# A change to a kernel

A Trainium2 kernel in Tile for eight cores. Each change is traced through the code before it is run; then its result is given, and at the end why.

## The inputs

From the reference program:

~~~python
D_MODEL = 1024
BATCH = 1
SEQ = 512
DEPTH = 2
GRID_W = 64
CTX_LEN = 256
N_BRANCH = 3
BRANCH_W = D_MODEL // 2
CONV_K = 31
DN_HEADS = 4
DN_HEAD_K = BRANCH_W // DN_HEADS
DN_HEAD_V = BRANCH_W // DN_HEADS
DN_CHUNK = 64
SHORT_K = 3
DA_HEADS = 4
DA_HEAD = BRANCH_W // (2 * DA_HEADS)
ROPE_BASE = 10000.0
Q_BLOCK = 128
RMS_EPS = 1e-6
LN_EPS = 1e-5
IN_WIDTHS = (BRANCH_W, BRANCH_W, BRANCH_W,
             BRANCH_W, BRANCH_W, BRANCH_W, BRANCH_W,
             2 * DN_HEADS, 2 * DN_HEADS,
             BRANCH_W, BRANCH_W, BRANCH_W, BRANCH_W,
             N_BRANCH * D_MODEL)
IN_SPLITS = tuple(sum(IN_WIDTHS[:i + 1]) for i in range(len(IN_WIDTHS) - 1))
N_IN = sum(IN_WIDTHS)
kernel_name = 'hybrid_conv_deltanet_diffattn_prefix_dit'
_drawn_inputs = setup_float32
def setup_float32(seed: int = 0) -> dict:
    key = jax.random.key(0)
    ks = jax.random.split(key, 24)
    f32 = jnp.float32
    nrm = lambda k, shape, s: jax.random.normal(k, shape, f32) * s
    dt = jnp.exp(jax.random.uniform(ks[11], (DEPTH, 2, DN_HEADS), f32, math.log(0.001), math.log(0.1)))
    return {
        'x': nrm(ks[0], (BATCH, SEQ, D_MODEL), 1.0),
        'c': nrm(ks[1], (BATCH, D_MODEL), 1.0),
        'ctx': nrm(ks[2], (BATCH, CTX_LEN, D_MODEL), 1.0),
        'c_ctx': nrm(ks[3], (D_MODEL,), 1.0),
        'w_ada': nrm(ks[4], (DEPTH, D_MODEL, 3 * D_MODEL), 0.5 * D_MODEL ** -0.5),
        'b_ada': nrm(ks[5], (DEPTH, 3 * D_MODEL), 0.01),
        'norm_g': 1.0 + nrm(ks[6], (DEPTH, D_MODEL), 0.02),
        'w_in': nrm(ks[7], (DEPTH, D_MODEL, N_IN), D_MODEL ** -0.5),
        'conv_w': nrm(ks[8], (DEPTH, CONV_K, BRANCH_W), CONV_K ** -0.5),
        'conv_b': nrm(ks[9], (DEPTH, BRANCH_W), 0.01),
        'conv_ln_g': 1.0 + nrm(ks[10], (DEPTH, BRANCH_W), 0.02),
        'conv_ln_b': nrm(ks[12], (DEPTH, BRANCH_W), 0.01),
        'dn_conv_w': nrm(ks[13], (DEPTH, SHORT_K, 3 * BRANCH_W), SHORT_K ** -0.5),
        'dn_a_log': jnp.log(jax.random.uniform(ks[14], (DEPTH, 2, DN_HEADS), f32, 1.0, 16.0)),
        'dn_dt_bias': dt + jnp.log(-jnp.expm1(-dt)),
        'dn_norm_g': 1.0 + nrm(ks[15], (DEPTH, DN_HEAD_V), 0.02),
        'da_q_norm_g': 1.0 + nrm(ks[16], (DEPTH, DA_HEAD), 0.02),
        'da_k_norm_g': 1.0 + nrm(ks[17], (DEPTH, DA_HEAD), 0.02),
        'da_lambda': nrm(ks[18], (DEPTH, 4, DA_HEAD), 0.1),
        'da_subln_g': 1.0 + nrm(ks[19], (DEPTH, 2 * DA_HEAD), 0.02),
        'w_branch': nrm(ks[20], (DEPTH, N_BRANCH, BRANCH_W, D_MODEL), BRANCH_W ** -0.5),
        'w_out': nrm(ks[21], (DEPTH, D_MODEL, D_MODEL), D_MODEL ** -0.5),
    }
def setup_float32(seed=0):
    import zlib
    import numpy as np
    out = dict(_drawn_inputs(seed))
    spreads = {}
    factors = {'b_ada': 5.97,
     'norm_g': 8.0,
     'conv_b': 8.0,
     'conv_ln_g': 8.0,
     'conv_ln_b': 8.0,
     'dn_norm_g': 8.0,
     'da_q_norm_g': 8.0,
     'da_k_norm_g': 8.0,
     'da_lambda': 4.456,
     'da_subln_g': 8.0}
    for name, (base, spread) in spreads.items():
        noise = np.random.default_rng([zlib.crc32(name.encode()), seed]).standard_normal(out[name].shape)
        drawn = base * np.exp(spread * noise) if base else spread * noise
        out[name] = jnp.asarray(drawn.astype(out[name].dtype))
    for name, factor in factors.items():
        out[name] = (out[name] * factor).astype(out[name].dtype)
    return out
def setup_inputs():
    return {k: jnp.asarray(v).astype(jnp.bfloat16) for k, v in setup_float32(0).items()}
~~~

## The kernel

This version passes the check below. Parts that the changes do not touch are left out, as marked.

~~~python
import math
import ml_dtypes
import numpy as np
import concourse.bass as bass
import concourse.tile as tile
from concourse import mybir
AF = mybir.ActivationFunctionType
ALU = mybir.AluOpType
F32 = mybir.dt.float32
BF = mybir.dt.bfloat16
H = mybir.dt.float16
I32 = mybir.dt.int32
LN2 = math.log(2.0)
P = 128
GROUP = [list(range(8))]
EPS = 1e-6
LN_EPS = 1e-5
BIG = -1.0e9
GS = ((0, 2, 256), (2, 4, 512))
PADOFF = (0, 258)
def input_shard_spec():
    ax = ("core_a", "core_b", "hbm")
    return {
        "x": (None, ax, None),
        "ctx": (None, ax, None),
        "w_ada": (None, None, ax),
        "b_ada": (None, ax),
    }
# ... lines 29 to 69 left out
def kernel(tc, ins, outs):
# ... lines 71 to 81 left out
    with st:
        cp = st.enter_context(tc.sbuf_pool(name="const", bufs=1))
        wp = st.enter_context(tc.sbuf_pool(name="weights", bufs=1))
        ap = st.enter_context(tc.sbuf_pool(name="acts", bufs=1))
        sp = st.enter_context(tc.sbuf_pool(name="small", bufs=2))
        pp = st.enter_context(tc.psum_pool(name="ps", bufs=2))
        def psum(name):
            return pp.tile([P, 512], F32, name=name, tag="ps")
        def psum2(name):
            return pp.tile([P, 512], F32, name=name, tag="pq")
        def psumb(name):
            return pp.tile([P, 512], F32, name=name, tag="po", bufs=2)
        def psumc(name):
            return pp.tile([P, 512], F32, name=name, tag="pc", bufs=2)
        def psum_bf(name, dt=BF):
            return pp.tile([P, 1024], dt, name=name, tag="pq")
        V, A, G = nc.vector, nc.scalar, nc.gpsimd
        xin = ap.tile([96, 1024], BF, name="xin", tag="e1")
        vr = cp.tile([38, P], BF, name="vr")
        cb = cp.tile([P, cb_np.shape[1]], BF, name="cb")
        wada0 = ap.tile([P, 8, 384], BF, name="wada0", tag="pT1")
# ... lines 103 to 116 left out
        def gated(dmas, after):
            for i in dmas:
                tc.add_manual_dep(
                    i.ins, after.ins.name,
                    mybir.DependencyInfo(mybir.DependencyClass.Sync, mybir.DependencyReason.DATA), reason="load later",
                )
        def load_win(l, names, d):
# ... lines 124 to 135 left out
            for name in names:
                ncols = sum(n for _, n in parts[name])
                t = wp.tile([P, 8, ncols], BF, name=f"w{name}{l}", tag=f"w{name}")
# ... lines 139 to 148 left out
        W = [{}, {}]
        load_win(0, ["dk"], W[0])
        dirc = cp.tile([P, 384], BF, name="dircs")
        nc.sync.dma_start(out=dirc[:], in_=dirc_d[bass.ds(sdir * 128, 128), :])
        tri, capP, capA = dirc[:, 0:128], dirc[:, 128:256], dirc[:, 256:384]
        pr1 = cp.tile([22, P], BF, name="pr1")
# ... lines 155 to 158 left out
        alog = cp.tile([P, 2, 16], BF, name="alog")
# ... lines 160 to 162 left out
        pr2 = cp.tile([100, 64], BF, name="pr2")
# ... lines 164 to 172 left out
        rope = cp.tile([P, 1024], F32, name="ropec")
        lamt = ap.tile([P, 2, 4, 64], BF, name="lamt", tag="oar")
        wada1 = [ap.tile([P, 4, 384], BF, name=f"wada1{i}", tag=("UW", "czr")[i]) for i in range(2)]
        def load_rest():
            ds_ = [nc.sync.dma_start(out=lamt[:], in_=ins["da_lambda"][:, :, :].flatten().partition_broadcast(P).rearrange("p (l a c) -> p l a c", l=2, a=4))]
            ds_ += load_win(0, ["dq", "dv", "qk"], W[0])
            ds_.append(nc.sync.dma_start(out=rope[:], in_=cs_d[:, :]))
            ds_ += load_win(0, ["av", "z", "vg", "ga"], W[0])
            for i in range(2):
                ds_.append(nc.sync.dma_start(out=wada1[i][:], in_=ins["w_ada"][1, 512 * i : 512 * i + 512].rearrange("(k p) n -> p k n", p=P)))
            return ds_
        def load_merge(l, after=None):
            d = {}
            dmas = []
            for n, nm in ((0, "wbc"), (2, "wba"), (1, "wbd")):
                t = wp.tile([P, 4, 1024], BF, name=f"{nm}{l}", tag=nm)
                dmas.append(nc.sync.dma_start(out=t[:], in_=ins["w_branch"][l, n].rearrange("(k p) n -> p k n", p=P)))
                d[nm] = t
            t = wp.tile([P, 8, 1024], BF, name=f"wo{l}", tag="wo")
# ... lines 192 to 196 left out
        warm = cp.tile([1, 1], F32, name="warm")
        V.memset(warm[:], 0.0)
        A.activation(warm[:], warm[:], AF.Exp)
        identf = cp.tile([P, P], F32, name="identf")
        V.tensor_copy(identf[:], ident)
        onesf = cp.tile([P, P], F32, name="onesf")
        G.memset(onesf[:], 1.0)
        ones = cp.tile([P, P], BF, name="ones")
        G.memset(ones[:], 1.0)
        ones_h = cp.tile([P, P], BF, name="ones_h")
        G.memset(ones_h[:], 1.0 / 128)
        ones_c = cp.tile([64, 64], BF, name="ones_c")
        G.memset(ones_c[:], 1.0 / 512)
        def rsq(dst, src, scale, eps, name, final=None):
            p, w = src.shape[0], src.shape[1]
            xv = sp.tile([p, w], F32, name=f"rx{name}", bufs=1)
            iv = sp.tile([p, w], I32, name=f"ri{name}", bufs=1)
            V.tensor_scalar(xv[:], src, scale, eps, ALU.mult, ALU.add)
            V.tensor_scalar(iv[:], xv[:].bitcast(I32), 1, None, ALU.logical_shift_right)
            V.tensor_scalar(dst.bitcast(I32), iv[:], -1, 0x5F3759DF, ALU.mult, ALU.add)
            t = iv[:].bitcast(F32)
            for it in range(2):
                V.tensor_tensor(t, dst, dst, ALU.mult)
                V.scalar_tensor_tensor(t, t, -0.5, xv[:], ALU.mult, ALU.mult)
                V.scalar_tensor_tensor(final if it == 1 and final is not None else dst, t, 1.5, dst, ALU.add, ALU.mult)
        def ln_refine(dst, w, n, name):
            e = sp.tile([P, n], F32, name=f"le{name}")
            d = sp.tile([P, n], F32, name=f"ld{name}")
            A.activation(e[:], dst, AF.Exp)
            V.tensor_tensor(d[:], w, e[:], ALU.add)
            V.reciprocal(d[:], d[:])
            V.tensor_tensor(e[:], w, e[:], ALU.subtract)
            V.tensor_tensor(e[:], e[:], d[:], ALU.mult)
            V.scalar_tensor_tensor(dst, e[:], 2.0, dst, ALU.mult, ALU.add)
        ps_v0 = psum_bf("ps_vr")
        nc.tensor.transpose(ps_v0[:, 0:38], vr[:], ident[0:38, 0:38])
        vc = cp.tile([P, 38], F32, name="vc")
# ... lines 234 to 237 left out
        cth = cp.tile([P, 2, 8], F32, name="cth")
        A.activation(cth[:], cvec, AF.Tanh, scale=0.5)
        cs = cp.tile([P, 2, 8], F32, name="cs")
        V.scalar_tensor_tensor(cs[:], cth[:], 1.0, cvec, ALU.add, ALU.mult)
        csb = cp.tile([P, 8, 4], H, name="csb")
# ... lines 243 to 246 left out
        def adaln(l, wsl):
            ps_a = psumc(f"ps_ada{l}")
            for j in range(3):
                o = j * 4
                for k in range(8):
                    nc.tensor.matmul(ps_a[:, o : o + 4], wsl(k, j), csb[:, k, :], start=k == 0, stop=k == 7)
            ada_s = cp.tile([P, 3, 2], F32, name=f"ada_s{l}")
            pav = ps_a[:, 0:12].rearrange("p (j w) -> p j w", j=3)
            V.tensor_tensor(ada_s[:], pav[:, :, 0:2], bada[:, l].unsqueeze(2).to_broadcast([P, 3, 2]), ALU.add)
            V.tensor_tensor(ada_s[:], pav[:, :, 2:4], ada_s[:], ALU.add)
            ada_r = cp.tile([P, 8, 6], F32, name=f"ada_r{l}")
            with tc.collective(replica_groups=GROUP, shared_outs=[ada_r[:]], sems=1) as cc:
                inc = cc.remote_dma_broadcast_einops(
                    ada_r[:], ada_s[:].rearrange("p j v -> p (j v)"), remote_sem=cc.sems[0], repeat="R p f -> S p R f"
                )
                cc.wait_inc(cc.sems[0], inc, acquire=[ada_r[:]])
            ada = cp.tile([P, 2, 24], F32, name=f"ada{l}")
            V.tensor_copy(
                ada[:].rearrange("p v (r j) -> p v r j", r=8), ada_r[:].rearrange("p r (j v) -> p v r j", j=3)
            )
            hA = cp.tile([P, 2, 8], F32, name=f"hA{l}")
            for v in range(2):
                V.scalar_tensor_tensor(hA[:, v, :], ada[:, v, 8:16], 1.0, normg[:, l], ALU.add, ALU.mult)
            return ada, hA
        ADA = [adaln(0, lambda k, j: wada0[:, k, j * 128 : (j + 1) * 128])]
        xres = cp.tile([96, 1024], F32, name="xres")
        G.tensor_copy(xres[:], xin[:])
        ss = cp.tile([96, 4], F32, name="ss")
        for half in range(2):
            junk = sp.tile([96, 512], BF, name="junk", bufs=1)
            A.activation(junk[:], xin[:, half * 512 : half * 512 + 512], AF.Square, accum_out=ss[:, half : half + 1])
        def params():
# ... lines 279 to 287 left out
            V.tensor_copy(cvbf[0:64, :], ps1[0:64, 98:100])
            V.tensor_copy(cvbf[64:128, :], ps1[0:64, 98:100])
            V.tensor_copy(lng[:].rearrange("p a l r -> p (a l r)"), ps1[0:64, 100:132])
            cwv = ps1[0:64, 32:94].rearrange("p (l k) -> p l k", l=2)
            for ei, eo, k0, n_, p0 in ((0, 0, 0, 16, 0), (1, 0, 1, 15, 0), (0, 1, 1, 15, 1), (1, 1, 0, 16, 0)):
                V.tensor_copy(cw[64 * ei : 64 * ei + 64, :, eo, p0 : p0 + n_], cwv[:, :, k0 : k0 + 2 * n_ - 1 : 2])
# ... lines 294 to 298 left out
        def lambdas():
            lamp = ap.tile([P, 4, 64], F32, name="lamp", tag="rb")
            lams = cp.tile([P, 4], F32, name="lams")
            lt = lamt[:].rearrange("p l (a b) c -> p (l a) b c", b=2)
            V.tensor_tensor(lamp[:], lt[:, :, 0, :], lt[:, :, 1, :], ALU.mult)
            V.tensor_reduce(lams[:], lamp[:], mybir.AxisListType.X, ALU.add)
            A.activation(lams[:], lams[:], AF.Exp)
            for l in range(2):
                V.tensor_tensor(neglam[:, l : l + 1], lams[:, 2 * l + 1 : 2 * l + 2], lams[:, 2 * l : 2 * l + 1], ALU.subtract)
                V.tensor_scalar(neglam[:, l : l + 1], neglam[:, l : l + 1], -lam_init[l], None, ALU.add)
        lam_init = [0.8 - 0.6 * math.exp(-0.3 * l) for l in range(2)]
        dnw = cp.tile([P, 18], BF, name="dnw")
        ogf = cp.tile([P, 2, 2], F32, name="ogf")
        qkgf = cp.tile([P, 2], F32, name="qkgf")
        cvbf = cp.tile([P, 2], F32, name="cvbf")
        lng = cp.tile([64, 2, 2, 8], BF, name="lng")
        cw = cp.tile([P, 2, 2, 16], BF, name="cw")
        G.memset(cw[:], 0.0)
        dtb = cp.tile([P, 2], F32, name="dtb")
        nega = cp.tile([P, 2], F32, name="nega")
        neglam = cp.tile([P, 2], F32, name="neglam")
        ident16 = cp.tile([P, P], H, name="ident16")
        rotf = cp.tile([P, P], F32, name="rotf")
        trif = cp.tile([P, P], F32, name="trif")
        def build_diag(l):
            dgs = cp.tile([P, 9, P], BF, name=f"dgs{l}", tag="dgs")
            dgc = cp.tile([P, 16, 128], BF, name=f"dgc{l}", tag="dgc")
# ... lines 326 to 339 left out
        ak = cp.tile([65, 768], H, name="ak")
        G.memset(ak[64:65, :], 64.0)
        pads = []
        for nm in ("k", "q", "v"):
            t = cp.tile([P, 772], H, name=f"pad_{nm}")
# ... lines 345 to 347 left out
        cpad = cp.tile([P, 256 + 512 + 64], H, name="cpad")
        G.memset(cpad[:], 0.0)
        Wb = W
        for l in range(2):
# ... lines 352 to 355 left out
            t0 = 32 if last else 0
            def tv(g):
                return slice(64, 96) if g == 0 else slice(0, 64)
            ada, hA = ADA[l]
            V.tensor_tensor(ss[:, 2:3], ss[:, 0:1], ss[:, 1:2], ALU.add)
            rx = sp.tile([96, 1], F32, name="rx")
            rsq(rx[:], ss[:, 2:3], 1.0 / 1024, EPS, "x")
            TN = (32, 64)
            hs = [[ap.tile([P, 4, TN[g]], H, name=f"hs{i}{g}") for g in range(2)] for i in range(2)]
            hT = [[ap.tile([P, 4, 8, TN[g]], H, name=f"hT{i}{g}") for g in range(2)] for i in range(2)]
            with tc.collective(replica_groups=GROUP, shared_outs=[t[:] for tt in hT for t in tt], sems=4) as cc:
                for i in range(2):
                    xsl = slice(512 * i, 512 * i + 512)
                    xn = ap.tile([96, 512], F32, name=f"xn{i}", tag=("t1", "t2")[i])
# ... lines 370 to 378 left out
                    for g in (1, 0):
                        v = 1 - g
                        hm = sp.tile([P, 4, TN[g]], F32, name=f"hm{g}", bufs=1)
# ... lines 382 to 398 left out
            def hmov(g, k):
                return hT[k // 4][g][:, k % 4].rearrange("p r t -> p (r t)")
            def proj(w, m0, m1, g, name, alloc=psum):
                if gate_mm[0] is not None:
                    with tc.issue_after(gate_mm[0].ins):
                        return proj_(w, m0, m1, g, name, alloc)
                return proj_(w, m0, m1, g, name, alloc)
            def proj_(w, m0, m1, g, name, alloc):
                ps = alloc(name)
                n = GS[g][2]
                for k in range(8):
                    first_mm = nc.tensor.matmul(
                        ps[0 : m1 - m0, 0:n], w[:, k, m0:m1], hmov(g, k), start=k == 0, stop=k == 7
                    )
                    mm_log.append(first_mm)
                return ps
            qkvT = {}
            cz_ps = {}
            bd = ap.tile([P, 768], F32, name="bd")
# ... lines 418 to 420 left out
            def dproj(nm, idx, g):
                if nm == "cz":
                    return proj(Wl["cz"], 0, 66, g, "ps_cz")
                return proj(Wl["d" + nm], 0, 128, g, f"ps_d{nm}")
            def dconv(nm, idx, g, ps):
                c0, nch, n = GS[g]
                if nm == "cz":
                    A.copy(bd[64:66, c0 * 128 : c0 * 128 + n], ps[64:66, 0:n])
                    if g in xg:
                        th = sp.tile([P, 512], H, name="th")
                        A.activation(th[0:64, 0:n], ps[0:64, 0:n], AF.Tanh, scale=0.5)
                        V.scalar_tensor_tensor(
                            czs[:, :, 1, tv(g)],
                            th[0:64, 0:n].rearrange("p (r t) -> p r t", r=8), 1.0,
                            ps[0:64, 0:n].rearrange("p (r t) -> p r t", r=8), ALU.add, ALU.mult,
                        )
                    return
                if nm not in qkvT:
                    qkvT[nm] = ap.tile([P, 768], H, name=f"d{nm}T")
# ... lines 440 to 448 left out
                th = sp.tile([P, 512], H, name="th")
                A.activation(th[:, 0:n], ps2[:, 0:n], AF.Tanh, scale=0.5)
                V.scalar_tensor_tensor(o[:, c0 * 128 : c0 * 128 + n], th[:, 0:n], 1.0, ps2[:, 0:n], ALU.add, ALU.mult)
            czs = ap.tile([64, 8, 2, tk], H, name=f"czs{l}", tag="czs")
            czr = ap.tile([64, 8, 2, tk], H, name=f"czr{l}", tag="czr")
# ... lines 454 to 478 left out
            sqk = ap.tile([P, 768], BF, name="sqk", tag="sqk")
            V.tensor_tensor(sqk[:], kT[:], kT[:], ALU.mult)
            sqq = ap.tile([P, 768], BF, name="sqq", tag="sqq")
# ... lines 482 to 491 left out
            zz = sp.tile([P, 2, 6], F32, name="zz")
# ... lines 493 to 495 left out
            az_ = sp.tile([P, 2, 6], F32, name="az_")
            V.scalar_tensor_tensor(az_[:], zz[:], -1.0, zz[:], ALU.mult, ALU.max)
            uu = sp.tile([P, 12], F32, name="uu")
            A.activation(uu[:], az_[:].rearrange("p a b -> p (a b)"), AF.Exp, scale=-1.0)
            wl = sp.tile([P, 24], F32, name="wl")
            yl = sp.tile([P, 24], F32, name="yl")
# ... lines 502 to 517 left out
            spl = sp.tile([P, 2, 6], F32, name="spl")
            V.scalar_tensor_tensor(spl[:], zz[:], 0.0, az_, ALU.max, ALU.add)
            gr = sp.tile([P, 3, 6], F32, name="gr")
# ... lines 521 to 523 left out
            grh = sp.tile([P, 3, 6], BF, name="grh")
            V.tensor_copy(grh[:], gr[:])
            grl = sp.tile([P, 3, 6], BF, name="grl")
# ... lines 527 to 530 left out
            cum = sp.tile([P, 2, 6], F32, name="cum")
            V.tensor_copy(cum[:], ps_cu[:, 0:12].rearrange("p (a c) -> p a c", a=2))
            colb = sp.tile([P, 6], F32, name="colb")
            V.scalar_tensor_tensor(colb[:], lr[:, 0:6], -0.5, cum[:, 0, :], ALU.mult, ALU.subtract)
            ex = sp.tile([P, 4, 6], F32, name="ex")
# ... lines 536 to 539 left out
            exs = sp.tile([P, 4, 6], F32, name="exs")
            A.activation(exs[:], ex[:], AF.Exp)
            UT = ap.tile([P, 6, P], H, name="UT", tag="UT")
            PT = ap.tile([P, 6, P], H, name="PT", tag="PT")
            qe = ap.tile([P, 768], H, name="qe", tag="qe")
            VK = ap.tile([P, 6, 256], H, name="VK", tag="xr")
            Kd = ap.tile([P, 6, P], H, name="Kd", tag="Kd")
# ... lines 547 to 559 left out
            for g in (0, 1):
# ... lines 561 to 563 left out
                dAe = ap.tile([P, 4, P], F32, name="dAe", tag="dA")
# ... lines 565 to 576 left out
                if g in xg:
                    ps_r1 = rows(g, 1, "ps_r1")
                    e1 = ap.tile([P, 512], F32, name="e1", tag="e1")
                    A.activation(e1[:, 0:n], ps_r1[:, 0:n], AF.Exp)
                    dP = ap.tile([P, 4, P], F32, name="dP")
# ... lines 582 to 585 left out
                    dPe = ap.tile([P, 4, P], F32, name="dPe", tag="dA")
# ... lines 587 to 597 left out
                for ci in range(nch):
                    cs_ = slice((c0 + ci) * 128, (c0 + ci + 1) * 128)
                    nc.tensor.transpose(ps_kt[:, ci * 128 : (ci + 1) * 128], kT[:, cs_], ident16[:])
                    nc.tensor.transpose(ps_vt[:, ci * 128 : (ci + 1) * 128], vT[:, cs_], ident16[:])
                def scale(o, ps, r):
                    V.tensor_tensor(
                        o,
                        ps[:, 0:n].rearrange("p (c i) -> p c i", c=nch),
                        exs[:, r, c0 : c0 + nch].unsqueeze(2).to_broadcast([P, nch, P]),
                        ALU.mult,
                    )
# ... lines 609 to 613 left out
            NT = [None] * 3
            for lv in range(7):
                for g in (1, 2, 0):
# ... lines 617 to 624 left out
                    if lv == 0:
                        new = sp.tile([P, 2, 2, P], H, name=f"NT{g}")
# ... lines 627 to 630 left out
                    Z = sp.tile([P, 2, P], H, name=f"Z{g}", bufs=1)
# ... lines 632 to 641 left out
                    new = sp.tile([P, 2, 2, P], H, name=f"NT{g}")
# ... lines 643 to 646 left out
            UW = ap.tile([P, 6, 256], H, name="UW", tag="UW")
            Mpos = ap.tile([P, 6, P], H, name="Mpos", tag="dkT")
            Bpos = ap.tile([P, 6, P], F32, name="Bpos", tag="e1")
            Qg = ap.tile([P, 6, P], H, name="Qg", tag="sqq")
            def pos(c):
                return sdir * (1 - 2 * c) + c if c < 2 else sdir * (7 - 2 * c) + c
            for c2 in range(3):
                ps_u = psum("ps_u")
                for e in range(2):
                    c = 2 * c2 + e
                    N_ = NT[c2][:, 0, e]
# ... lines 658 to 685 left out
            Spos = ap.tile([P, 6, P], H, name="Spos", tag="sqk")
            Snat = ap.tile([P, 6, P], H, name="Snat", tag="dvT")
            G.memset(Snat[:], 0.0)
            def chunkof(p):
                return pos(p)
# ... lines 691 to 697 left out
            ods = ap.tile([P, 8, tk], H, name=f"ods{l}", tag="qe")
            odr = ap.tile([P, 8, tk], H, name=f"odr{l}", tag="odr")
# ... lines 700 to 710 left out
            aq = ap.tile([65, 768], H, name="aq")
            av = ap.tile([P, 6, P], H, name="av")
            ps_as = psumb("ps_as")
            sqa = ap.tile([P, 768], BF, name="sqa")
            qkraw = ap.tile([P, 768], F32, name="qkraw")
# ... lines 716 to 723 left out
            ra = sp.tile([P, 12], F32, name="ra")
            rsq(ra[:], ps_as[:, 0:12], 1.0 / 64, EPS, "a")
            rah = sp.tile([P, 12], BF, name="rah")
            V.tensor_copy(rah[:], ra[:])
            ral = sp.tile([P, 12], BF, name="ral")
            V.tensor_tensor(ral[:], ra[:], rah[:], ALU.subtract)
            for g in (0, 1):
# ... lines 731 to 744 left out
                else:
                    xgn = ap.tile([P, 512], F32, name="xgn", tag="rb")
# ... lines 747 to 749 left out
                    t1 = ap.tile([P, 512], F32, name="t1")
                    G.tensor_tensor(t1[:], xgn[:], rope[:, 0:512], ALU.mult)
                    t2 = ap.tile([P, 512], F32, name="t2")
# ... lines 753 to 762 left out
            oas = ap.tile([P, 8, tk], H, name=f"oas{l}", tag="dqT")
            oar = ap.tile([P, 8, tk], H, name=f"oar{l}", tag="oar")
            for g in xg:
                c0, nch, n = GS[g]
                kgs = [0] if g == 0 else [0, 1]
                mx = sp.tile([P, 2, 4], F32, name="mx")
# ... lines 769 to 775 left out
                nm = sp.tile([P, 4], BF, name="nm")
                if g == 1:
                    mm = sp.tile([P, 4], F32, name="mm")
# ... lines 779 to 787 left out
                pT = ap.tile([P, nk, n], H, name=f"pT{g}", tag=f"pT{g}")
# ... lines 789 to 801 left out
                rs = sp.tile([P, 4], H, name="rs")
                with nc.allow_low_precision("normalizer rounded like its product"):
                    V.reciprocal(rs[:, 0:nch], ps_su[:, 0:nch])
                ps_rb = psumb("ps_rb")
                for ci in range(nch):
                    o = ps_rb[:, ci * 128 : (ci + 1) * 128]
                    nc.tensor.matmul(o, rs[:, ci : ci + 1].to_broadcast([P, P]), ident16[:], start=True, stop=True)
                rb = ap.tile([P, 512], F32, name="rb", tag="rb")
                A.copy(rb[:, 0:n], ps_rb[:, 0:n])
                V.tensor_tensor(
                    oas[:, :, tv(g)],
                    ps_av[:, 0:n].rearrange("p (r t) -> p r t", r=8),
                    rb[:, 0:n].rearrange("p (r t) -> p r t", r=8), ALU.mult,
                )
            zs = ap.tile([P, 8, tk], H, name=f"zs{l}", tag="zs")
            zr = ap.tile([P, 8, tk], H, name=f"zr{l}", tag="zr")
            for g in xg[::-1]:
                c0, nch, n = GS[g]
                ps = proj(Wl["z"], 0, 128, g, "ps_z_", psumc)
                th = sp.tile([P, 512], H, name="thc")
# ... lines 822 to 827 left out
            for g in xg[::-1]:
                c0, nch, n = GS[g]
                ps = proj(Wl["vg"], 0, 128, g, "ps_vg", psumc)
                th = sp.tile([P, 512], H, name="thc")
# ... lines 832 to 835 left out
            for g in xg[::-1]:
# ... lines 837 to 842 left out
                for e in range(2):
                    A.activation(
                        czs[:, :, 0, tv(g)][:, :, e::2], ps_cv[64 * e : 64 * e + 64, 0 : n // 2].rearrange("p (r t) -> p r t", r=8),
                        AF.Identity, bias=cvbf[64 * e : 64 * e + 64, l : l + 1],
                    )
            def a2a(pairs):
                with tc.collective(replica_groups=GROUP, shared_outs=[o[:] for o, _, _ in pairs], sems=len(pairs)) as cc:
                    for i, (o, s_, pat) in enumerate(pairs):
                        inc = cc.remote_dma_broadcast_einops(o[:], s_[:], remote_sem=cc.sems[i], rearrange=pat)
                        cc.wait_inc(cc.sems[i], inc, acquire=[o[:]])
            marks = {}
            def branch(y, w, alloc, name):
                po = ap.tile([P, 8, tk], H, name=f"{name}{l}", tag={"pc": "pc", "pa": "UT", "pd": "Kd"}[name])
                for half in range(2):
                    ps = alloc("ps_br")
                    for d4 in range(4):
                        dt_ = half * 4 + d4
                        for k in range(4):
                            marks["b" + name] = nc.tensor.matmul(
                                ps[:, d4 * tk : (d4 + 1) * tk], Wl[w][:, k, dt_ * 128 : (dt_ + 1) * 128], y[:, k, :],
                                start=k == 0, stop=k == 3,
                            )
                    A.copy(po[:, half * 4 : half * 4 + 4].rearrange("p d t -> p (d t)"), ps[:, 0 : 4 * tk])
                return po
            def headnorm(o, zog, name, alloc):
                sq = ap.tile([P, 4, tk], BF, name=f"sqh{name}{l}", tag="sqh")
                V.tensor_tensor(sq[:], o[:], o[:], ALU.mult)
                ps = alloc("ps_hn")
                for h in range(4):
                    hn_mm = nc.tensor.matmul(ps[0:tk, h : h + 1], sq[:, h, :], ones_h[:, 0:1], start=True, stop=True)
                marks[name] = hn_mm
                V.tensor_tensor(o[:], o[:], zog[:], ALU.mult)
                rf = sp.tile([tk, 4], F32, name=f"rf{tk}")
                r_ = sp.tile([tk, 4], H, name=f"rh{tk}")
                rsq(rf[:], ps[0:tk, 0:4], 1.0, EPS, f"h{tk}", final=r_[:])
                ps2 = alloc("ps_hr")
                for h in range(4):
                    nc.tensor.matmul(
                        ps2[:, h * tk : (h + 1) * tk], r_[:, h : h + 1].to_broadcast([tk, P]), ident16[0:tk, 0:tk], start=True, stop=True
                    )
                y = ap.tile([P, 4, tk], H, name=f"{name}{l}", tag=name)
                V.tensor_tensor(y[:], o[:], ps2[:, 0 : 4 * tk].rearrange("p (h t) -> p h t", h=4), ALU.mult)
                return y
            if l == 0:
                ADA.append(adaln(1, lambda k, j: wada1[k // 4][:, k % 4, j * 128 : (j + 1) * 128]))
# ... lines 888 to 890 left out
            for zi in range(2):
                t = ap.tile([P, 4, tk], H, name=f"zog{zi}{l}", tag=f"zog{zi}")
# ... lines 893 to 895 left out
            ps_mu = psumc("ps_mu")
            for r in range(8):
                nc.tensor.matmul(ps_mu[0:64, 0:tk], ones_c[:], czr[:, r, 0, :], start=r == 0, stop=r == 7)
            xc = ap.tile([64, 8, tk], H, name=f"xc{l}", tag="mb")
            V.tensor_tensor(xc[:], czr[:, :, 0, :], ps_mu[0:64, 0:tk].unsqueeze(1).to_broadcast([64, 8, tk]), ALU.subtract)
            sqc = ap.tile([64, 8, tk], BF, name=f"sqc{l}", tag="sqa")
            A.activation(sqc[:], xc[:], AF.Square)
            ps_var = psumc("ps_var")
            for r in range(8):
                nc.tensor.matmul(ps_var[0:64, 0:tk], ones_c[:], sqc[:, r, :], start=r == 0, stop=r == 7)
            rv = sp.tile([64, 96], F32, name="rv", bufs=1)
            rsq(rv[:, 0:tk], ps_var[0:64, 0:tk], 1.0, LN_EPS, f"v{tk}")
            cy = ap.tile([64, 8, tk], F32, name=f"cy{l}", tag="bd")
            V.tensor_tensor(cy[:], xc[:], rv[:, 0:tk].unsqueeze(1).to_broadcast([64, 8, tk]), ALU.mult)
            V.tensor_tensor(cy[:], cy[:], lng[:, 0, l, :].unsqueeze(2).to_broadcast([64, 8, tk]), ALU.mult)
            V.tensor_tensor(cy[:], cy[:], lng[:, 1, l, :].unsqueeze(2).to_broadcast([64, 8, tk]), ALU.add)
            ct = ap.tile([64, 8, tk], H, name=f"ct{l}", tag="mb")
            A.activation(ct[:], cy[:], AF.Tanh, scale=0.5)
            V.scalar_tensor_tensor(cy[:], ct[:], 1.0, cy[:], ALU.add, ALU.mult)
            yc = ap.tile([P, 4, tk], H, name=f"yc{l}", tag="yc")
            for e in range(2):
                V.scalar_tensor_tensor(
                    yc[64 * e : 64 * e + 64], cy[:].rearrange("p (h s) t -> p h s t", s=2)[:, :, e, :], 0.25,
                    czr[:].rearrange("p (h s) a t -> p h s a t", s=2)[:, :, e, 1, :], ALU.mult, ALU.mult,
                )
# ... lines 921 to 923 left out
            od = ap.tile([P, 4, tk], F32, name=f"od{l}", tag="dP")
# ... lines 925 to 927 left out
            a2a(((oar, oas, "R p S t -> S p R t"),))
            oav = oar[:].rearrange("p (h s) t -> p h s t", s=2)
            oa = ap.tile([P, 4, tk], F32, name=f"oa{l}", tag="dA")
# ... lines 931 to 933 left out
            gl = ap.tile([P, 8, 96], H, name=f"gl{l}", tag="gl")
            A.activation(gl[:, :, 0:64], ada[:, 0, 16:24].unsqueeze(2).to_broadcast([P, 8, 64]), AF.Copy, scale=0.5)
            A.activation(gl[:, :, 64:96], ada[:, 1, 16:24].unsqueeze(2).to_broadcast([P, 8, 32]), AF.Copy, scale=0.5)
            gatT = ap.tile([96, 1024], F32, name=f"gatT{l}", tag="gatT")
# ... lines 938 to 943 left out
            def gates(js):
                pairs = []
                for j in js:
                    gate_mm[0] = (ods_mm, marks["bpd"], marks["yd"])[j]
                    gs = ap.tile([P, 8, tk], H, name=f"gs{j}{l}", tag=(f"gs{j}", "PT", "gs2")[j])
                    gr[j] = ap.tile([P, 8, tk], H, name=f"gr{j}{l}", tag=f"gr{j}")
                    for g in xg[::-1]:
                        n = GS[g][2]
                        ps = proj(Wl["ga"], 128 * j, 128 * j + 128, g, "ps_ga", psum2)
                        A.activation(gs[:, :, tv(g)], ps[:, 0:n].rearrange("p (r t) -> p r t", r=8), AF.Tanh, scale=0.5)
                    pairs.append((gr[j], gs, "R p S t -> S p R t"))
                a2a(pairs)
            gates((0, 2))
            m = ap.tile([P, 8, tk], H, name=f"m{l}", tag="qkraw")
            V.scalar_tensor_tensor(m[:], gr[0][:], 1.0, pc[:], ALU.add, ALU.mult)
            V.scalar_tensor_tensor(pa[:], gr[2][:], 1.0, pa[:], ALU.add, ALU.mult)
            V.tensor_tensor(m[:], m[:], pa[:], ALU.add)
            gates((1,))
            mb = ap.tile([P, 8, tk], H, name=f"mb{l}", tag="mb")
            for half in range(2):
                hh = slice(4 * half, 4 * half + 4)
                V.scalar_tensor_tensor(pd[:, hh], gr[1][:, hh], 1.0, pd[:, hh], ALU.add, ALU.mult)
                V.tensor_tensor(mb[:, hh], m[:, hh], pd[:, hh], ALU.add)
# ... lines 967 to 972 left out
            if last:
                xo = ap.tile([64, 1024], BF, name="xo", tag="rb")
            for half in range(2):
                cols = slice(half * 512, half * 512 + 512)
                tmp = ap.tile([96, 512], F32, name=f"tmp{l}{half}", tag=("t1", "t2")[half])
# ... lines 978 to 980 left out
                else:
                    V.tensor_tensor(xres[:, cols], xres[:, cols], tmp[:], ALU.add)
                    junk = sp.tile([96, 512], BF, name="junk", bufs=1)
                    A.activation(junk[:], xres[:, cols], AF.Square, accum_out=ss[:, half : half + 1])
        xall = wp.tile([64, 8, 1024], BF, name="xall", tag="wo")
# ... lines 986 to 990 left out
~~~

## The check

Each version is built for the chip and then run in the instruction-level simulator with its race detector on. The run must end, and the outputs must be finite and agree with the reference within bounds. A version can fail by a data race, a semaphore race, a deadlock, NaN or inf, wrong values, a read of memory that it has not written, or a refusal by the build. The simulator fills memory that was never written with NaN and refuses most reads of bytes that still belong to an earlier tile. Tile gives a tile its slot at its first write; tiles of one tag take their slots in the order in which the code first writes them, while other ready work may be reordered; a deadlock over slots is found when the kernel is built.

## Change 1, to the kernel above

~~~diff
--- before.py
+++ after.py
@@ -16,6 +16,7 @@
 EPS = 1e-6
 LN_EPS = 1e-5
 BIG = -1.0e9
+RS_C2, RS_B, RS_A, RS_MAGIC = 0.1507669062096281, -3.2899232491135417, 4.86530448411514, float(0x5F360000)
 GS = ((0, 2, 256), (2, 4, 512))
 PADOFF = (0, 258)
 def input_shard_spec():
@@ -205,20 +206,20 @@
         G.memset(ones[:], 1.0)
         ones_h = cp.tile([P, P], BF, name="ones_h")
         G.memset(ones_h[:], 1.0 / 128)
-        ones_c = cp.tile([64, 64], BF, name="ones_c")
-        G.memset(ones_c[:], 1.0 / 512)
+        ones_c = cp.tile([P, P], BF, name="ones_c")
+        G.memset(ones_c[:], 0.0)
+        for e in range(2):
+            G.memset(ones_c[64 * e : 64 * e + 64, 64 * e : 64 * e + 64], 1.0 / 512)
         def rsq(dst, src, scale, eps, name, final=None):
             p, w = src.shape[0], src.shape[1]
             xv = sp.tile([p, w], F32, name=f"rx{name}", bufs=1)
-            iv = sp.tile([p, w], I32, name=f"ri{name}", bufs=1)
-            V.tensor_scalar(xv[:], src, scale, eps, ALU.mult, ALU.add)
-            V.tensor_scalar(iv[:], xv[:].bitcast(I32), 1, None, ALU.logical_shift_right)
-            V.tensor_scalar(dst.bitcast(I32), iv[:], -1, 0x5F3759DF, ALU.mult, ALU.add)
-            t = iv[:].bitcast(F32)
-            for it in range(2):
-                V.tensor_tensor(t, dst, dst, ALU.mult)
-                V.scalar_tensor_tensor(t, t, -0.5, xv[:], ALU.mult, ALU.mult)
-                V.scalar_tensor_tensor(final if it == 1 and final is not None else dst, t, 1.5, dst, ALU.add, ALU.mult)
+            t = sp.tile([p, w], F32, name=f"ri{name}", bufs=1)
+            V.tensor_scalar(xv[:], src, scale * RS_C2, eps * RS_C2, ALU.mult, ALU.add)
+            V.tensor_scalar(dst.bitcast(I32), xv[:].bitcast(I32), -0.5, RS_MAGIC, ALU.mult, ALU.add)
+            V.tensor_tensor(t[:], dst, dst, ALU.mult)
+            V.tensor_tensor(t[:], t[:], xv[:], ALU.mult)
+            V.scalar_tensor_tensor(t[:], t[:], RS_B, t[:], ALU.add, ALU.mult)
+            V.scalar_tensor_tensor(final if final is not None else dst, t[:], RS_A, dst, ALU.add, ALU.mult)
         def ln_refine(dst, w, n, name):
             e = sp.tile([P, n], F32, name=f"le{name}")
             d = sp.tile([P, n], F32, name=f"ld{name}")
@@ -254,6 +255,8 @@
             pav = ps_a[:, 0:12].rearrange("p (j w) -> p j w", j=3)
             V.tensor_tensor(ada_s[:], pav[:, :, 0:2], bada[:, l].unsqueeze(2).to_broadcast([P, 3, 2]), ALU.add)
             V.tensor_tensor(ada_s[:], pav[:, :, 2:4], ada_s[:], ALU.add)
+            return ada_s
+        def adaln_x(l, ada_s):
             ada_r = cp.tile([P, 8, 6], F32, name=f"ada_r{l}")
             with tc.collective(replica_groups=GROUP, shared_outs=[ada_r[:]], sems=1) as cc:
                 inc = cc.remote_dma_broadcast_einops(
@@ -268,7 +271,7 @@
             for v in range(2):
                 V.scalar_tensor_tensor(hA[:, v, :], ada[:, v, 8:16], 1.0, normg[:, l], ALU.add, ALU.mult)
             return ada, hA
-        ADA = [adaln(0, lambda k, j: wada0[:, k, j * 128 : (j + 1) * 128])]
+        ADA = [adaln_x(0, adaln(0, lambda k, j: wada0[:, k, j * 128 : (j + 1) * 128]))]
         xres = cp.tile([96, 1024], F32, name="xres")
         G.tensor_copy(xres[:], xin[:])
         ss = cp.tile([96, 4], F32, name="ss")
@@ -287,7 +290,8 @@
             V.tensor_copy(qkgf[64:128, :], ps1[0:64, 96:98])
             V.tensor_copy(cvbf[0:64, :], ps1[0:64, 98:100])
             V.tensor_copy(cvbf[64:128, :], ps1[0:64, 98:100])
-            V.tensor_copy(lng[:].rearrange("p a l r -> p (a l r)"), ps1[0:64, 100:132])
+            for e in range(2):
+                V.tensor_copy(lng[64 * e : 64 * e + 64].rearrange("p a l r -> p (a l r)"), ps1[0:64, 100:132])
             cwv = ps1[0:64, 32:94].rearrange("p (l k) -> p l k", l=2)
             for ei, eo, k0, n_, p0 in ((0, 0, 0, 16, 0), (1, 0, 1, 15, 0), (0, 1, 1, 15, 1), (1, 1, 0, 16, 0)):
                 V.tensor_copy(cw[64 * ei : 64 * ei + 64, :, eo, p0 : p0 + n_], cwv[:, :, k0 : k0 + 2 * n_ - 1 : 2])
@@ -311,7 +315,7 @@
         ogf = cp.tile([P, 2, 2], F32, name="ogf")
         qkgf = cp.tile([P, 2], F32, name="qkgf")
         cvbf = cp.tile([P, 2], F32, name="cvbf")
-        lng = cp.tile([64, 2, 2, 8], BF, name="lng")
+        lng = cp.tile([P, 2, 2, 8], BF, name="lng")
         cw = cp.tile([P, 2, 2, 16], BF, name="cw")
         G.memset(cw[:], 0.0)
         dtb = cp.tile([P, 2], F32, name="dtb")
@@ -356,6 +360,8 @@
             t0 = 32 if last else 0
             def tv(g):
                 return slice(64, 96) if g == 0 else slice(0, 64)
+            def tvh(g):
+                return slice(32, 48) if g == 0 else slice(0, 32)
             ada, hA = ADA[l]
             V.tensor_tensor(ss[:, 2:3], ss[:, 0:1], ss[:, 1:2], ALU.add)
             rx = sp.tile([96, 1], F32, name="rx")
@@ -429,11 +435,12 @@
                     if g in xg:
                         th = sp.tile([P, 512], H, name="th")
                         A.activation(th[0:64, 0:n], ps[0:64, 0:n], AF.Tanh, scale=0.5)
-                        V.scalar_tensor_tensor(
-                            czs[:, :, 1, tv(g)],
-                            th[0:64, 0:n].rearrange("p (r t) -> p r t", r=8), 1.0,
-                            ps[0:64, 0:n].rearrange("p (r t) -> p r t", r=8), ALU.add, ALU.mult,
-                        )
+                        for e in range(2):
+                            V.scalar_tensor_tensor(
+                                czs[64 * e : 64 * e + 64, :, 1, tvh(g)],
+                                th[0:64, e:n:2].rearrange("p (r t) -> p r t", r=8), 1.0,
+                                ps[0:64, e:n:2].rearrange("p (r t) -> p r t", r=8), ALU.add, ALU.mult,
+                            )
                     return
                 if nm not in qkvT:
                     qkvT[nm] = ap.tile([P, 768], H, name=f"d{nm}T")
@@ -449,8 +456,8 @@
                 th = sp.tile([P, 512], H, name="th")
                 A.activation(th[:, 0:n], ps2[:, 0:n], AF.Tanh, scale=0.5)
                 V.scalar_tensor_tensor(o[:, c0 * 128 : c0 * 128 + n], th[:, 0:n], 1.0, ps2[:, 0:n], ALU.add, ALU.mult)
-            czs = ap.tile([64, 8, 2, tk], H, name=f"czs{l}", tag="czs")
-            czr = ap.tile([64, 8, 2, tk], H, name=f"czr{l}", tag="czr")
+            czs = ap.tile([P, 8, 2, tk // 2], H, name=f"czs{l}", tag="czs")
+            czr = ap.tile([P, 8, 2, tk // 2], H, name=f"czr{l}", tag="czr")
             pend = []
             for u in units:
                 if u[0] == "v" and u[2] == 1:
@@ -799,20 +806,23 @@
                         nc.tensor.matmul(
                             ps_su[:, ci : ci + 1], pT[:, kt, ci * 128 : (ci + 1) * 128], ones[:, 0:1], start=kt == 0, stop=kt == nk - 1
                         )
-                rs = sp.tile([P, 4], H, name="rs")
-                with nc.allow_low_precision("normalizer rounded like its product"):
-                    V.reciprocal(rs[:, 0:nch], ps_su[:, 0:nch])
-                ps_rb = psumb("ps_rb")
-                for ci in range(nch):
-                    o = ps_rb[:, ci * 128 : (ci + 1) * 128]
-                    nc.tensor.matmul(o, rs[:, ci : ci + 1].to_broadcast([P, P]), ident16[:], start=True, stop=True)
-                rb = ap.tile([P, 512], F32, name="rb", tag="rb")
-                A.copy(rb[:, 0:n], ps_rb[:, 0:n])
-                V.tensor_tensor(
-                    oas[:, :, tv(g)],
-                    ps_av[:, 0:n].rearrange("p (r t) -> p r t", r=8),
-                    rb[:, 0:n].rearrange("p (r t) -> p r t", r=8), ALU.mult,
-                )
+                def att_fin(g=g, c0=c0, nch=nch, n=n, ps_su=ps_su, ps_av=ps_av):
+                    rs = sp.tile([P, 4], H, name="rs")
+                    with nc.allow_low_precision("normalizer rounded like its product"):
+                        V.reciprocal(rs[:, 0:nch], ps_su[:, 0:nch])
+                    ps_rb = psumb("ps_rb")
+                    for ci in range(nch):
+                        o = ps_rb[:, ci * 128 : (ci + 1) * 128]
+                        nc.tensor.matmul(o, rs[:, ci : ci + 1].to_broadcast([P, P]), ident16[:], start=True, stop=True)
+                    rb = ap.tile([P, 512], F32, name="rb", tag="rb")
+                    A.copy(rb[:, 0:n], ps_rb[:, 0:n])
+                    V.tensor_tensor(
+                        oas[:, :, tv(g)],
+                        ps_av[:, 0:n].rearrange("p (r t) -> p r t", r=8),
+                        rb[:, 0:n].rearrange("p (r t) -> p r t", r=8), ALU.mult,
+                    )
+                if g == 0:
+                    att_fin()
             zs = ap.tile([P, 8, tk], H, name=f"zs{l}", tag="zs")
             zr = ap.tile([P, 8, tk], H, name=f"zr{l}", tag="zr")
             for g in xg[::-1]:
@@ -840,11 +850,10 @@
                 for t in range(16):
                     s0 = off - 15 + 2 * t
                     nc.tensor.matmul(ps_cv[:, 0 : n // 2], dgc[:, t, :], cpad[:, s0 : s0 + n : 2], start=t == 0, stop=t == 15)
-                for e in range(2):
-                    A.activation(
-                        czs[:, :, 0, tv(g)][:, :, e::2], ps_cv[64 * e : 64 * e + 64, 0 : n // 2].rearrange("p (r t) -> p r t", r=8),
-                        AF.Identity, bias=cvbf[64 * e : 64 * e + 64, l : l + 1],
-                    )
+                A.activation(
+                    czs[:, :, 0, tvh(g)], ps_cv[:, 0 : n // 2].rearrange("p (r t) -> p r t", r=8),
+                    AF.Identity, bias=cvbf[:, l : l + 1],
+                )
             def a2a(pairs):
                 with tc.collective(replica_groups=GROUP, shared_outs=[o[:] for o, _, _ in pairs], sems=len(pairs)) as cc:
                     for i, (o, s_, pat) in enumerate(pairs):
@@ -866,7 +875,7 @@
                 return po
             def headnorm(o, zog, name, alloc):
                 sq = ap.tile([P, 4, tk], BF, name=f"sqh{name}{l}", tag="sqh")
-                V.tensor_tensor(sq[:], o[:], o[:], ALU.mult)
+                marks["sq" + name] = V.tensor_tensor(sq[:], o[:], o[:], ALU.mult)
                 ps = alloc("ps_hn")
                 for h in range(4):
                     hn_mm = nc.tensor.matmul(ps[0:tk, h : h + 1], sq[:, h, :], ones_h[:, 0:1], start=True, stop=True)
@@ -884,7 +893,7 @@
                 V.tensor_tensor(y[:], o[:], ps2[:, 0 : 4 * tk].rearrange("p (h t) -> p h t", h=4), ALU.mult)
                 return y
             if l == 0:
-                ADA.append(adaln(1, lambda k, j: wada1[k // 4][:, k % 4, j * 128 : (j + 1) * 128]))
+                ada_s1 = adaln(1, lambda k, j: wada1[k // 4][:, k % 4, j * 128 : (j + 1) * 128])
             a2a(((zr, zs, "R p S t -> S p R t"),))
             zrv = zr[:].rearrange("p (h s) t -> p h s t", s=2)
             zog = []
@@ -893,41 +902,48 @@
                 V.tensor_scalar(t[:], zrv[:, :, zi, :], ogf[:, zi, l : l + 1], None, ALU.mult)
                 zog.append(t)
             a2a(((czr, czs, "R p S a t -> S p R a t"),))
+            th_ = tk // 2
             ps_mu = psumc("ps_mu")
             for r in range(8):
-                nc.tensor.matmul(ps_mu[0:64, 0:tk], ones_c[:], czr[:, r, 0, :], start=r == 0, stop=r == 7)
-            xc = ap.tile([64, 8, tk], H, name=f"xc{l}", tag="mb")
-            V.tensor_tensor(xc[:], czr[:, :, 0, :], ps_mu[0:64, 0:tk].unsqueeze(1).to_broadcast([64, 8, tk]), ALU.subtract)
-            sqc = ap.tile([64, 8, tk], BF, name=f"sqc{l}", tag="sqa")
+                nc.tensor.matmul(ps_mu[:, 0:th_], ones_c[:], czr[:, r, 0, :], start=r == 0, stop=r == 7)
+            xc = ap.tile([P, 8, th_], H, name=f"xc{l}", tag="mb")
+            V.tensor_tensor(xc[:], czr[:, :, 0, :], ps_mu[:, 0:th_].unsqueeze(1).to_broadcast([P, 8, th_]), ALU.subtract)
+            sqc = ap.tile([P, 8, th_], BF, name=f"sqc{l}", tag="sqa")
             A.activation(sqc[:], xc[:], AF.Square)
             ps_var = psumc("ps_var")
             for r in range(8):
-                nc.tensor.matmul(ps_var[0:64, 0:tk], ones_c[:], sqc[:, r, :], start=r == 0, stop=r == 7)
-            rv = sp.tile([64, 96], F32, name="rv", bufs=1)
-            rsq(rv[:, 0:tk], ps_var[0:64, 0:tk], 1.0, LN_EPS, f"v{tk}")
-            cy = ap.tile([64, 8, tk], F32, name=f"cy{l}", tag="bd")
-            V.tensor_tensor(cy[:], xc[:], rv[:, 0:tk].unsqueeze(1).to_broadcast([64, 8, tk]), ALU.mult)
-            V.tensor_tensor(cy[:], cy[:], lng[:, 0, l, :].unsqueeze(2).to_broadcast([64, 8, tk]), ALU.mult)
-            V.tensor_tensor(cy[:], cy[:], lng[:, 1, l, :].unsqueeze(2).to_broadcast([64, 8, tk]), ALU.add)
-            ct = ap.tile([64, 8, tk], H, name=f"ct{l}", tag="mb")
+                nc.tensor.matmul(ps_var[:, 0:th_], ones_c[:], sqc[:, r, :], start=r == 0, stop=r == 7)
+            rv = sp.tile([P, 48], F32, name="rv", bufs=1)
+            rsq(rv[:, 0:th_], ps_var[:, 0:th_], 1.0, LN_EPS, f"v{tk}")
+            cy = ap.tile([P, 8, th_], F32, name=f"cy{l}", tag="bd")
+            V.tensor_tensor(cy[:], xc[:], rv[:, 0:th_].unsqueeze(1).to_broadcast([P, 8, th_]), ALU.mult)
+            V.tensor_tensor(cy[:], cy[:], lng[:, 0, l, :].unsqueeze(2).to_broadcast([P, 8, th_]), ALU.mult)
+            V.tensor_tensor(cy[:], cy[:], lng[:, 1, l, :].unsqueeze(2).to_broadcast([P, 8, th_]), ALU.add)
+            ct = ap.tile([P, 8, th_], H, name=f"ct{l}", tag="mb")
             A.activation(ct[:], cy[:], AF.Tanh, scale=0.5)
             V.scalar_tensor_tensor(cy[:], ct[:], 1.0, cy[:], ALU.add, ALU.mult)
             yc = ap.tile([P, 4, tk], H, name=f"yc{l}", tag="yc")
-            for e in range(2):
-                V.scalar_tensor_tensor(
-                    yc[64 * e : 64 * e + 64], cy[:].rearrange("p (h s) t -> p h s t", s=2)[:, :, e, :], 0.25,
-                    czr[:].rearrange("p (h s) a t -> p h s a t", s=2)[:, :, e, 1, :], ALU.mult, ALU.mult,
-                )
+            for par in range(2):
+                for e in range(2):
+                    p0 = slice(64 * par, 64 * par + 64)
+                    V.scalar_tensor_tensor(
+                        yc[64 * e : 64 * e + 64, :, par::2], cy[p0].rearrange("p (h s) t -> p h s t", s=2)[:, :, e, :], 0.25,
+                        czr[p0].rearrange("p (h s) a t -> p h s a t", s=2)[:, :, e, 1, :], ALU.mult, ALU.mult,
+                    )
             pc = branch(yc, "wbc", psumc, "pc")
             a2a(((odr, ods, "R p S t -> S p R t"),))
             odv = odr[:].rearrange("p (h s) t -> p h s t", s=2)
-            od = ap.tile([P, 4, tk], F32, name=f"od{l}", tag="dP")
+            od = ap.tile([P, 4, tk], H, name=f"od{l}", tag="dP")
             V.tensor_tensor(od[:], odv[:, :, 0, :], odv[:, :, 1, :], ALU.add)
             yd = headnorm(od, zog[0], "yd", psum)
             pd = branch(yd, "wbd", psum, "pd")
+            if l == 0:
+                ADA.append(adaln_x(1, ada_s1))
+            with tc.issue_after(marks["sqyd"].ins):
+                att_fin()
             a2a(((oar, oas, "R p S t -> S p R t"),))
             oav = oar[:].rearrange("p (h s) t -> p h s t", s=2)
-            oa = ap.tile([P, 4, tk], F32, name=f"oa{l}", tag="dA")
+            oa = ap.tile([P, 4, tk], H, name=f"oa{l}", tag="dA")
             V.scalar_tensor_tensor(oa[:], oav[:, :, 1, :], neglam[:, l : l + 1], oav[:, :, 0, :], ALU.mult, ALU.add)
             ya = headnorm(oa, zog[1], "ya", psumb)
             pa = branch(ya, "wba", psumb, "pa")
@@ -944,7 +960,7 @@
             def gates(js):
                 pairs = []
                 for j in js:
-                    gate_mm[0] = (ods_mm, marks["bpd"], marks["yd"])[j]
+                    gate_mm[0] = (ods_mm, marks["yd"], marks["bpd"])[j]
                     gs = ap.tile([P, 8, tk], H, name=f"gs{j}{l}", tag=(f"gs{j}", "PT", "gs2")[j])
                     gr[j] = ap.tile([P, 8, tk], H, name=f"gr{j}{l}", tag=f"gr{j}")
                     for g in xg[::-1]:
@@ -953,17 +969,18 @@
                         A.activation(gs[:, :, tv(g)], ps[:, 0:n].rearrange("p (r t) -> p r t", r=8), AF.Tanh, scale=0.5)
                     pairs.append((gr[j], gs, "R p S t -> S p R t"))
                 a2a(pairs)
-            gates((0, 2))
+            gates((0,))
             m = ap.tile([P, 8, tk], H, name=f"m{l}", tag="qkraw")
             V.scalar_tensor_tensor(m[:], gr[0][:], 1.0, pc[:], ALU.add, ALU.mult)
-            V.scalar_tensor_tensor(pa[:], gr[2][:], 1.0, pa[:], ALU.add, ALU.mult)
-            V.tensor_tensor(m[:], m[:], pa[:], ALU.add)
             gates((1,))
+            V.scalar_tensor_tensor(pd[:], gr[1][:], 1.0, pd[:], ALU.add, ALU.mult)
+            V.tensor_tensor(m[:], m[:], pd[:], ALU.add)
+            gates((2,))
             mb = ap.tile([P, 8, tk], H, name=f"mb{l}", tag="mb")
             for half in range(2):
                 hh = slice(4 * half, 4 * half + 4)
-                V.scalar_tensor_tensor(pd[:, hh], gr[1][:, hh], 1.0, pd[:, hh], ALU.add, ALU.mult)
-                V.tensor_tensor(mb[:, hh], m[:, hh], pd[:, hh], ALU.add)
+                V.scalar_tensor_tensor(pa[:, hh], gr[2][:, hh], 1.0, pa[:, hh], ALU.add, ALU.mult)
+                V.tensor_tensor(mb[:, hh], m[:, hh], pa[:, hh], ALU.add)
             ps_w = [psum("ps_wo"), psum("ps_wo")]
             for k in range(8):
                 for half in range(2):
~~~

### Trace

1. The diff, hunk by hunk.
- Constants `RS_C2, RS_B, RS_A, RS_MAGIC` are added.
- `ones_c` grows from [64,64] to a block-diagonal [P,P]. `rsq` is rewritten: integer seed, then one polynomial step.
- `adaln` is split. `adaln_x(1, ...)` moves after `branch(yd, ...)`.
- `lng` goes to 128 partitions. `tvh` is new. `czs`/`czr` become [P,8,2,tk//2], with token parity in the partition half.
- The last group's attention normalisation becomes `att_fin`, run later under `issue_after(marks["sqyd"].ins)`. It touches tags "rb" and "po".
- The conv layer norm runs at width `th_` = tk//2. `yc` is written by four strided instructions.
- `od` and `oa` go from F32 to H. The gates run as three exchanges (0), (1), (2), with other `gate_mm` marks.

2. `ones_c`: the whole tile is set to 0.0, then [0:64,0:64] and [64:128,64:128] to 1/512. All 128x128 elements are written before use. The product sums 64 channels times 8 ranks within one parity half, which is 512 terms. This closes.

3. Parity layout of `czs`, l = 0, tk = 96. For g = 1, `tvh` is 0:32. `th[0:64, e:512:2]` has 256 columns, viewed as 8 x 32, matching `czs[64*e:64*e+64, :, 1, 0:32]`. For g = 0, n = 256 gives 128 columns, 8 x 16, matching 32:48. For l = 1, tk = 64 gives width 32, filled by g = 1 alone. Column n is rank*64+t for g = 1 and rank*32+t for g = 0, and 64 and 32 are even, so parity of the column is parity of t. The conv plane takes `ps_cv[:, 0:n//2]` with all 128 partitions and `cvbf[:, l:l+1]`, whose halves are both filled. This closes.

4. `yc`: for par 0 and 1 and e 0 and 1, the destination is `yc[64*e:64*e+64, :, par::2]`, 4 x 48 elements. The sources come from partitions 64*par. Both SBUF tensor inputs, `cy[p0]` and `czr[p0]`, start in the same quadrant, so the hang condition on two differing input quadrants in the Trainium skill's VectorE page is not met. All even and odd tokens are written. This closes.

5. Does `rsq` still give 1/sqrt(x)? Take scale 1, eps about 0, src = 1.
- `xv` = 0.150767 = 1.20614 * 2^-3, bits 0x3E1A62BF.
- The second instruction converts the integer to fp32, multiplies by -0.5 and adds 0x5F360000: 0x5F360000 - 0x1F0D3160 = 0x4028CEA0, a float of 2.6376. The Trainium skill's VectorE page says integers are exact only below 2^24. The rounding here touches low mantissa bits only and is harmless in a seed.
- `t` = 2.6376^2 * 0.150767 = 1.0489.
- `t` = (1.0489 - 3.28992) * 1.0489 = -2.3506.
- `dst` = (-2.3506 + 4.8653) * 2.6376 = 6.633.
The result should be 1. The old code gives 0x5F3759DF minus half the bits of 1.0, near 0.966, and two Newton steps bring it to 1.

6. Could this be special to x = 1? Take `xv` = 1, so x = 6.633. The seed is 0x3F760000 = 0.961, `t` = 0.9236, the bracket is 0.9236 * (0.9236 - 3.2899) + 4.8653 = 2.680, and `dst` = 2.575. The true value is 0.388, again a ratio of 6.63. In general the polynomial follows 2.5754/sqrt(t), so the result is 2.5754/sqrt(xv). With 2.5754^2 = 6.633 and `xv` = x/6.633, that is 6.633/sqrt(x). `RS_C2` is the reciprocal of the factor that these coefficients need. The error is present on every schedule.

7. Does a later line cancel it? Callers still pass 1/1024 with EPS for `rx`, 1/64 for `ra`, 1.0 for head norms and 1.0 with LN_EPS for `rv`. None is altered by the diff, and `normg`, `lng` and `ogf` receive no compensating factor in it. `hT` is therefore 6.63 times too large, and tanh gates are not scale-free. Correct values are excluded.

8. Finite or not? `da_q_norm_g` and `da_k_norm_g` are near 8. Correct query and key heads have norm about 8*8 = 64, so a logit is at most about 4096/8 = 512 if the usual 1/8 applies; the lines with the scale are left out. With each side multiplied by 6.63, logits grow 44 times, to about 8,000 for an ordinary row maximum. The shift `nm` is a BF tile with an 8-bit significand, so at 8,000 its rounding error reaches about 16, and about 32 just above. `pT` is H, and exp of anything above 11.1 exceeds 65504. Some rows would exceed it. A sum of inf gives a reciprocal of 0, and inf * 0 is NaN in the `oas` product. The exact exponent lines are left out, so this path is likely rather than certain.

9. A second path to inf is `V.tensor_tensor(o[:], o[:], zog[:], ALU.mult)` with `o` now H. Projections have std near 53 and maxima near 300. A silu gate of 300 times a gain of 8 is 2,400, and `oa` can be several hundred. The product passes 65504. The later `y` in H is also multiplied by a 6.63 times too large norm. With correct scale these products stay near 10^4, so the H change alone is not the evident fault.

10. `att_fin` for g = 1: `ps_su` and `ps_av` stay live longer. Their allocation is left out. Printed intermediate users are `psumc` for z, vg, mu, var and `branch` pc, and `psum` for yd. If both sit in "po", `ps_rb` takes the slot freed by the reciprocal, as before. `sqyd` depends on `ods`, not on `oas`, so the queue edge makes no printed cycle. "rb" is taken before `xo` in writing order. No failure follows.

11. `ada_s1` is a named const tile per l, read later by `adaln_x(1, ...)` before `ADA[1]` is used. `gates` (0), (1), (2) use separate `gr{j}` tags. `marks["yd"]` and `marks["bpd"]` exist by then, and `pa` and `pd` are each consumed once. This closes.

12. Ranking: the factor 6.633 in `rsq` is certain and is met at the first `rsq(rx[:], ...)`. Layout, slots and exchanges give nothing from the printed lines. The scaled values should overflow fp16 in the attention exponentials or head products, so inf or NaN is forecast. Finite wrong values are the alternative if those overflows do not occur.

Verdict before the run: it produces NaN or inf (chance of passing: 3 in 100).

### Result

The version produced NaN or inf.

~~~text
concourse.bass_interp.WorkerFailure: Worker process crashed during simulation: 1 (exit code 1), 2 (exit code 1), 3 (exit code 1), 4 (exit code 1), 5 (exit code 1), 6 (exit code 1), 7 (exit code 1), 8 (exit code 1)
Worker 1 raised bass_rust.NonfiniteError: pT0_1225 has 30 nonfinite elements, 0.091552734375%
(The other workers' errors are in this exception's `raised`, and on stderr.)
~~~

## Trying a fix

Steps 5, 6 and 8 found it: the `rsq` factor of 6.633 enters both query and key through `ra`, so the logits grow 44 times and the BF shift `nm` likely lets exponents pass fp16 in `pT0_1225`, 30 elements. Scale and eps need the reciprocal of `RS_C2`.

~~~diff
--- before.py
+++ after.py
@@ -215,5 +215,5 @@
             xv = sp.tile([p, w], F32, name=f"rx{name}", bufs=1)
             t = sp.tile([p, w], F32, name=f"ri{name}", bufs=1)
-            V.tensor_scalar(xv[:], src, scale * RS_C2, eps * RS_C2, ALU.mult, ALU.add)
+            V.tensor_scalar(xv[:], src, scale / RS_C2, eps / RS_C2, ALU.mult, ALU.add)
             V.tensor_scalar(dst.bitcast(I32), xv[:].bitcast(I32), -0.5, RS_MAGIC, ALU.mult, ALU.add)
             V.tensor_tensor(t[:], dst, dst, ALU.mult)
~~~

With `xv` = 6.633 x, the polynomial's 2.5754/sqrt(xv) is 1/sqrt(x); at the sampled t of 0.9236, 1 and 1.0489 it stays within about 3e-5. Every caller is cured by the one line, and no tile or instruction is added. The remaining risk is a fault hidden so far: overflow or rounding in the H tiles `od` and `oa`, or a race around the delayed `att_fin` and exchanges. A pass is likelier. Chance of passing: 83 in 100.

The patched version passed the check.

The pass confirms that the wrong factor in `rsq` was what stopped the run, and the H tiles, delayed `att_fin` and split exchanges also pass; the patched version was not run on a chip. The link from `nm` to inf rests on left-out lines and was not tested separately. The patch cures the fault and gives up nothing of the change. The value of `RS_C2` itself is another place to mend.

## Why change 1 failed

The deciding rule is arithmetic in the code. A prescale c and a polynomial with gain k around a seed for 1/sqrt(c x) return k/sqrt(c x), so c must equal k squared. The change used the reciprocal of that value. Before the change the last step, `-0.5` and `1.5` on the unscaled `xv`, had 1/sqrt(x) as its fixed point, which protected these lines.

On a chip the same instructions compute the same wrong factor, so the norms would be wrong there too (not run); this is harm, not only a checker's objection.

The trace in hindsight. The forecast was right, and steps 5 and 6 decided it with the factor 6.633.

Step 5 is false in "bits 0x3E1A62BF": `RS_C2` is 0x3E1A62A4. Conversion of that integer to fp32 rounds it to 0x3E1A62C0, whose half is 0x1F0D3160, so 0x4028CEA0 still comes out before the last rounding. The float 2.6376 and the result 6.633 stand. Step 6 is false in "`t` = 0.9236": the seed 0.9609375 squared is 0.9234; the bracket is still 2.680. The section on the fix repeats the 0.9236; its bound of about 3e-5 holds at 0.9234 too.

Step 8 picked the right tile but rested on left-out scale, maximum and exponent lines and on guessed logit sizes. Step 10 guessed the left-out allocation of `ps_su` and `ps_av`, and its list of printed `psumc` users leaves out `ps_ada1`, which `adaln(1, ...)` takes before `att_fin` at l = 0. Step 9's fp16 overflow is a second path that the same factor could drive, but the run stopped at `pT0` and does not show it; the patched version keeps the H tiles and passes. The result settles step 12's doubt about finite values.

To carry over. When a change replaces Newton steps in a reciprocal square root by fitted constants, evaluate the new sequence by hand at one input such as 1 and check that a prescale and the polynomial's gain cancel rather than multiply.
